# A change to a kernel

A Trainium2 kernel in raw Bass. Each change is traced through the code before it is run; then its result is given, and at the end why.

## The inputs

From the reference program:

~~~python
D_MODEL = 1024
BATCH = 1
SEQ = 256
DEPTH = 2
N_A = DEPTH // 2
N_B = DEPTH - N_A
PLE_DIM = 256
EPS = 1e-6
NEG = -1e30
BIG = 1e30
RET_HEADS = D_MODEL // 256
RET_QK_DIM = D_MODEL // RET_HEADS
RET_V_DIM = 2 * RET_QK_DIM
RET_QK_W = RET_HEADS * RET_QK_DIM
RET_V_W = RET_HEADS * RET_V_DIM
RET_CHUNK = 128
ROPE_BASE = 10000.0
NSA_DK = 128
NSA_DV = 128
NSA_W = 2 * D_MODEL
NSA_HEADS = NSA_W // NSA_DV
NSA_GROUPS = 4
NSA_HPG = NSA_HEADS // NSA_GROUPS
NSA_KV_W = NSA_GROUPS * NSA_DK
CMP_LEN = 32
CMP_STRIDE = 16
CMP_HIDDEN = 256
SEL_BLOCK = 64
N_SEL = 16
WIN = 512
Q_BLOCK = 128
DEPTH_2 = 1
CHUNK = 128
A_GROUPS = 8
A_GROUP_DIM = D_MODEL // A_GROUPS
A_WIDTH = A_GROUPS * A_GROUP_DIM
B_HEADS = 8
B_QK_DIM = 64
B_V_DIM = 2 * B_QK_DIM
B_QK_WIDTH = B_HEADS * 2 * B_QK_DIM
B_WIDTH = B_HEADS * B_V_DIM
ROPE_THETA = 10000.0
LN_EPS = 1e-5
RMS_EPS = 1e-5
DEEPNORM_ALPHA = (2 * DEPTH_2) ** 0.25
DEEPNORM_BETA = (8 * DEPTH_2) ** -0.25
IN_WIDTH = sum(IN_SIZES)
def setup_inputs(seed=0):
    out = dict(first_inputs(seed))
    for name, value in second_inputs(seed + 1).items():
        if name != "x":
            out[name + "_2"] = value
    return out
def setup_inputs(seed=0):
    import zlib
    import numpy as np
    out = dict(_drawn_inputs(seed))
    spreads = {}
    factors = {'ret_norm': 3.101,
     'ret_gn': 6.519,
     'kv_norm': 8.0,
     'cmp_pe_k': 8.0,
     'cmp_pe_v': 26.574,
     'nsa_norm': 8.0,
     'ple_norm': 24.772,
     'final_norm': 3.001,
     'a_ln_g_2': 8.0,
     'a_ln_b_2': 45.459,
     'a_b_s_2': 8.0,
     'b_lam_q1_2': 3.611,
     'b_lam_k1_2': 8.0,
     'b_lam_q2_2': 64.0,
     'b_lam_k2_2': 64.0,
     'b_subln_g_2': 31.88}
    for name, (base, spread) in spreads.items():
        noise = np.random.default_rng([zlib.crc32(name.encode()), seed]).standard_normal(out[name].shape)
        drawn = base * np.exp(spread * noise) if base else spread * noise
        out[name] = __import__('jax').numpy.asarray(drawn.astype(out[name].dtype))
    for name, factor in factors.items():
        out[name] = (out[name] * factor).astype(out[name].dtype)
    return out
~~~

## The kernel

This version passes the check below. Parts that the changes do not touch are left out, as marked.

~~~python
from contextlib import ExitStack
import numpy as np
import concourse.bass as bass
from concourse import mybir
F32 = mybir.dt.float32
F32R = mybir.dt.float32r
I32 = mybir.dt.int32
ALU = mybir.AluOpType
ACT = mybir.ActivationFunctionType
AX_X = mybir.AxisListType.X
P = 128
D = 1024
T = 256
MT = T // P
KD = D // P
# ... lines 16 to 21 left out
CMP_LEN, CMP_STRIDE, CMP_HID = 32, 16, 256
NCMP = (T - CMP_LEN) // CMP_STRIDE + 1
NBLK = NG * NCMP
# ... lines 25 to 40 left out
CH = 2048
MISC = 4
WARM = (4, 1)
HALF = 512
def shape_constants():
    f = np.float32
    part = np.arange(P)
    cols = {}
# ... lines 49 to 78 left out
class Plan:
# ... lines 80 to 89 left out
        self.blocks = {}
        self.opened = 0
    def block(self, name, chunks, orient, xt):
        self.blocks[name] = dict(chunks=chunks, orient=orient, xt=xt)
    def half(self, name, i, part, rows=False):
# ... lines 95 to 140 left out
    def raws(self):
# ... lines 142 to 144 left out
        at = 0
        for c, (_, _, ks, width, *_) in enumerate(self.chunks):
            if c < small:
                i, at = at // CH, at + len(ks) * width
# ... lines 149 to 196 left out
    for i, part in enumerate(["kc", "vc", "ks", "vs", "kw", "vw"]):
# ... lines 198 to 221 left out
def tensor_order(plan):
# ... lines 223 to 267 left out
    r("ks", [0])
    r("cmp_k", [0])
    r("ks", [1])
# ... lines 271 to 290 left out
    for g in range(NG):
# ... lines 292 to 295 left out
        for part in range(2):
            for hd in range(2 * part, 2 * part + 2):
                m("S", g, 1, hd)
                m("T", g, 1, hd)
            plan.half(fill[1][0], fill[1][1], part)
# ... lines 301 to 373 left out
    m("mT", 0)
    m("mT", 1)
    plan.half("wb1", 1, 1)
    r("wo0", [0])
    m("mT", 2)
    m("mT", 3)
    r("wo1", [0])
    for part in range(MT):
        plan.half("wo0", 1, part)
        plan.half("wo1", 1, part)
def xt_order():
# ... lines 385 to 397 left out
    o += [(n, j) for n in ("yaT", "obT", "mT") for j in range(4)]
    return {n: i for i, n in enumerate(o)}
def xt_needed(name, i, j):
# ... lines 401 to 412 left out
    if name in ("kc", "vc", "ks", "vs", "kw", "vw"):
# ... lines 414 to 426 left out
    if name.startswith("wo"):
        return ("mT", two)
    return ("norm", "fin", two)
def build(nc, w, consts, ret_consts, out):
    plan = Plan()
    weight_blocks(plan, w)
    tensor_order(plan)
    plan.slots(plan.chunk_no[("ks", 1)], plan.upto[("T", NG - 1, 1, HPG - 1)] + AHEAD)
# ... lines 435 to 437 left out
    with ExitStack() as ctx:
        def sb(name, shape, dt=F32):
            return ctx.enter_context(nc.sbuf_tensor(name, shape, dt))
        def sem(name):
            return ctx.enter_context(nc.semaphore(name))
        raw = [sb(f"raw{i}", [P, CH]) for i in range(RAW_SLOTS)]
        whi = [sb(f"whi{i}", [P, CH], F32R) for i in range(SPLIT_SLOTS)]
        wlo = [sb(f"wlo{i}", [P, CH], F32R) for i in range(SPLIT_SLOTS)]
        xhi = {s: sb(f"xhi{s}", [P, KD, T], F32R) for s in "ABC"}
        xlo = {s: sb(f"xlo{s}", [P, KD, T], F32R) for s in "ABC"}
        phi = sb("phi", [P, 2, T], F32R)
        plo = sb("plo", [P, 2, T], F32R)
        keysA_last = sb("keysA_last", [P, KEYS_A], F32R)
        h = sb("h", [P, MT, D])
# ... lines 452 to 454 left out
        head = sb("head", [P, P + KD])
        cbuf = sb("cbuf", [P, sum(const_w[k] for k in CONST_ORDER + list(COLUMNS))])
        cv, at = {"ident": head[:, 0:P], "ret": head[:, P:P + KD]}, 0
        for k in CONST_ORDER + list(COLUMNS):
            cv[k] = cbuf[:, at:at + const_w[k]]
            at += const_w[k]
        ident = cv["ident"]
        gains = sb("gains", [P, 2, D])
        gain = [gains[:, i] for i in range(2)]
        p_in = sb("p_in", [P, PLE // P, T])
# ... lines 465 to 471 stand in the diff
        ARENA = 15104
        arena = sb("arena", [P, ARENA])
        here = [0]
        regions = {}
        def carve(name, n, shape=None, start=None):
            a = here[0] if start is None else start
            here[0] = a + n
# ... lines 479 to 497 left out
        rc, at = {}, 0
        for k in RET_CONST_ORDER:
            rc[k] = rbuf[:, at:at + const_w[k]]
            at += const_w[k]
# ... lines 502 to 514 left out
        blk = [carve(f"blk{i}", CMP_LEN * NBLK) for i in range(2)]
# ... lines 516 to 518 left out
        for i, K in enumerate((P, T)):
# ... lines 520 to 523 left out
        keysA = [[(keysA7[:, 4 * lo + g] if 4 * lo + g < 7 else keysA_last[:]) for g in range(NG)] for lo in range(2)]
        keysB8 = wlo[SPLIT_SLOTS - 1][:].rearrange("p (g n) -> p g n", n=2 * P)
        keysB = [[keysB8[:, 4 * lo + g] for g in range(NG)] for lo in range(2)]
# ... lines 527 to 555 left out
        rot = sb("rot", [P, 2, MT, BQK // 2])
        posi = sb("posi", [P, MT], I32)
# ... lines 558 to 626 left out
        ob_copied = sem("ob_copied")
        normed_heads_ready = sem("normed_heads_ready")
        silu_zb_ready = sem("silu_zb_ready")
        gates_ready = sem("gates_ready")
        gates_used = sem("gates_used")
        merged_ready = sem("merged_ready")
        lam_ready = sem("lam_ready")
# ... lines 634 to 639 stand in the diff
        scaled = sem("scaled")
        branch_gates_ready = sem("branch_gates_ready")
        keys_hi_ready = sem("keys_hi_ready")
        keys_lo_ready = sem("keys_lo_ready")
        queries_hi_ready = sem("queries_hi_ready")
        vcmp_hi_ready = sem("vcmp_hi_ready")
        stack_zero = sem("stack_zero")
# ... lines 647 to 657 left out
        def bank(*name):
            return mps[(plan.misc_no[name] - shift) % MISC]
# ... lines 660 to 665 left out
            eng.wait_ge(misc_full[i % MISC], i // MISC + 1)
        def pair(name):
            return acc[plan.block_no[name] % 2]
        def block_wait(eng, name):
            eng.wait_ge(chunk_used, plan.done_at[name])
        nat_no = {n: i for i, n in enumerate(n for n in plan.block_no if plan.blocks[n]["orient"] == "nat")}
        def tile_wait(eng, name, m):
            if m == 0:
# ... lines 674 to 679 stand in the diff
            count = [0]
            def on(ins):
                count[0] += 1
                ins.then_inc(semaphore, 1)
                return semaphore, count[0]
            return on
        NORMS = ["ret", "ple0", "kv", "ple1", "fin"]
        ones = gains[:, 0, 0:P]
        def first_columns(k):
            at_ = k // 4 * T
            return bank("norm", "ret", k % 4)[:, at_:at_ + T]
# ... lines 691 to 696 left out
        def raw_part(c):
            i, at, _ = plan.raw[c]
            return raw[i][:, at:at + len(plan.chunks[c][2]) * plan.chunks[c][3]]
# ... lines 700 to 704 left out
        def _(sp):
            for m in range(MT):
                sp.dma_start(h[:, m], w["x"][0, m * P:m * P + P]).then_inc(x_in[m], 16)
            for c, (key, src, ks, width, *_) in enumerate(plan.chunks):
                if plan.raw_before[c] is not None:
                    sp.wait_ge(lo_done, plan.pieces_upto[plan.raw_before[c] + 1])
                n = len(ks) * width
# ... lines 712 to 725 left out
        def _(pool):
# ... lines 727 to 731 left out
            def load_gain(n):
                src, slot = broadcast[n]
                pool.dma_start(gain[slot], src.to_broadcast([P, D])).then_inc(gain_in[slot], 16)
# ... lines 735 to 756 left out
            for i, kv in enumerate("kv"):
# ... lines 758 to 765 left out
            for i, nm_ in enumerate(["b_lam_q1_2", "b_lam_k1_2", "b_lam_q2_2", "b_lam_k2_2"]):
# ... lines 767 to 786 left out
            for m in range(MT):
                rsqrt(ms[:, m:m + 1], rstd[:, m:m + 1], 1)
                if m == 0:
                    roots_done["out"] = pows[0]
                    pool.wait_ge(gain_in[0], 48)
                    for b in range(2):
                        pool.wait_ge(scaled, b + 1)
                        piece = h[:, 0, b * HALF:b * HALF + HALF]
                        nc.gpsimd.tensor_tensor(piece, piece, gain[0][:, b * HALF:b * HALF + HALF], ALU.add)\
                            .then_inc(first_rows_out, 1)
        @block.scalar
        def _(act):
            done = [0]
            xts = [0]
            def split_until(n):
                while done[0] < min(n, len(plan.chunks)):
# ... lines 803 to 806 left out
                    for piece in plan.pieces[c]:
                        nc.scalar.activation(whi[plan.slot[c]][:, piece], raw_part(c)[:, piece], ACT.Copy)\
# ... lines 809 to 820 left out
            def square(m, nb, piece=None):
                if piece is not None:
                    act.wait_ge(residual_piece, piece)
                if ssq_last:
                    act.wait_ge(*ssq_last.pop())
                ssq_last.append(ssq_on(nc.scalar.activation(
                    junk[:, 0:HALF], h[:, m, nb * HALF:nb * HALF + HALF], ACT.Square, scale=float(D) ** -0.5,
                    accum_out=ssq[:, m, nb:nb + 1])))
            def squares(first, nb):
                for m in range(MT):
                    square(m, nb, first + nb * MT + m + 1)
# ... lines 832 to 843 left out
            def norm_hi_pair(n, s, j):
                for k in (2 * j, 2 * j + 1):
                    ins = nc.scalar.activation(xhi[s][:, k], bank("norm", n, j)[:, (k % 2) * T:(k % 2) * T + T],
# ... lines 847 to 862 left out
            for m in range(MT):
                act.wait_ge(x_in[m], 16)
                for nb in range(2):
                    square(m, nb)
                split_until(len(FIRST_CUTS) + m)
            def y_hi(hd):
                act.wait_ge(const_in, 16)
                for j in range(2):
                    misc_wait(act, "onT", hd, j)
                    for f in range(2):
                        k = 4 * hd + 2 * j + f
                        ins = nc.scalar.activation(xhi["BC"[k // KD]][:, k % KD], bank("onT", hd, j)[:, f * T:f * T + T],
# ... lines 875 to 911 left out
            def ple_gate(n):
                act.wait_ge(root_done, roots_done[("ple0", "ple1", "fin")[n]])
                roots = (rstd, rstd, root_fin)[n]
                for i in range(2):
                    name = f"ple{n}_{i}"
                    split_until(plan.ahead(plan.upto[name], AHEAD if n else AHEAD - i))
                    for m in range(MT):
                        tile_wait(act, name, m)
# ... lines 920 to 943 left out
            def sparse_attention():
# ... lines 945 to 955 left out
                def hidden_T(i):
# ... lines 957 to 959 left out
                    else:
                        whole = bank("hidT", i)
# ... lines 962 to 1092 left out
            def second_block():
# ... lines 1094 to 1163 left out
                for st in plan.sched[start:]:
                    if st[0] == "chunk":
                        name, last = st[1], st[4]
# ... lines 1167 to 1194 left out
                for b in range(2):
                    piece = h[:, 0, b * HALF:b * HALF + HALF]
                    nc.scalar.activation(piece, piece, ACT.Copy, scale=rstd[:, 0:1]).then_inc(scaled, 1)
            second_block()
        @block.vector
        def _(dve):
# ... lines 1201 to 1206 left out
            def split_until(n):
                while done[0] < min(n, len(plan.chunks)):
                    c = done[0]
                    for i, piece in enumerate(plan.pieces[c]):
                        dve.wait_ge(hi_done, plan.pieces_upto[c] + i + 1)
                        nc.vector.tensor_tensor(wlo[plan.slot[c]][:, piece], raw_part(c)[:, piece],
                                                whi[plan.slot[c]][:, piece].bitcast(F32),
                                                ALU.subtract).then_inc(lo_done, 1)
                    done[0] += 1
            def link(ins):
                reached = step_on(ins)
                dve.wait_ge(*reached)
                return reached
# ... lines 1220 to 1267 left out
            def residual(names, n, s):
                for i, name in enumerate(names):
                    split_until(plan.ahead(plan.upto[name], AHEAD - i if n == "ple0" else AHEAD))
                    for m in range(MT):
                        tile_wait(dve, name, m)
                        piece = h[:, m, i * HALF:i * HALF + HALF]
# ... lines 1274 to 1279 left out
            def ple_add(n, norm):
                for i in range(2):
                    split_until(plan.ahead(plan.upto[f"ple{n}_{i}"], AHEAD - i if norm == "kv" else AHEAD))
                    dve.wait_ge(ple_emb_ready, 2 * n + 2 if n < 2 else 6)
                    for m in range(MT):
# ... lines 1285 to 1289 left out
                        piece = h[:, m, i * HALF:i * HALF + HALF]
# ... lines 1291 to 1389 left out
            def sparse_attention():
# ... lines 1391 to 1403 left out
                def blocks(i, name):
                    before_block(name)
                    pe_rows = cv[("pe_k", "pe_v")[i]]
                    dst = blk[i].rearrange("p (l g n) -> p l g n", l=CMP_LEN, g=NG)
                    for b in range(2):
                        ps = pair(name)[b]
                        whole = ps[:]
                        win = bass.AP(whole.tensor, whole.offset,
                                      [whole.ap[0], (1, CMP_LEN), (T, 2), (CMP_STRIDE, NCMP)])
                        add = pe_rows.unsqueeze(2).unsqueeze(3).to_broadcast([P, CMP_LEN, 2, NCMP])
                        ins = nc.vector.tensor_tensor(dst[:, :, 2 * b:2 * b + 2, :], win, add, ALU.add)
                    freed[name] = blk_on(ins)
                key_lo_on = signal(keys_lo_ready)
                def keys_lo(name, at_, n):
                    dve.wait_ge(keys_hi_ready, n)
                    for b in range(2):
                        src = pair(name)[b][:].rearrange("p (a t) -> p a t", a=2)
                        two = slice(2 * b, 2 * b + 2)
                        if b == 0:
                            nc.vector.tensor_tensor(keysA7[:, 4:6, at_:at_ + P], src[:, :, 0:P],
                                                    keysA7[:, 0:2, at_:at_ + P].bitcast(F32), ALU.subtract)
                        else:
                            for g in (2, 3):
                                nc.vector.tensor_tensor(keysA[1][g][:, at_:at_ + P], src[:, g - 2, 0:P],
                                                        keysA[0][g][:, at_:at_ + P].bitcast(F32), ALU.subtract)
                        ins = nc.vector.tensor_tensor(keysB8[:, 4 + 2 * b:6 + 2 * b, at_:at_ + P], src[:, :, P:T],
                                                      keysB8[:, two, at_:at_ + P].bitcast(F32), ALU.subtract)
                    freed[name] = key_lo_on(ins)
                def keys_lo_cmp():
                    dve.wait_ge(keys_hi_ready, 3)
                    for g in range(NG):
                        ins = nc.vector.tensor_tensor(keysA[1][g][:, 2 * P:KEYS_A],
                                                      bank("kcmp")[:, g * NCMP:g * NCMP + KCMP],
                                                      keysA[0][g][:, 2 * P:KEYS_A].bitcast(F32), ALU.subtract)
                    freed[("kcmp",)] = key_lo_on(ins)
                q_lo_on = signal(queries_ready)
                def queries_lo(g):
                    name = f"nsa_q{g}"
                    dve.wait_ge(queries_hi_ready, g + 1)
                    for b in range(2):
                        ins = nc.vector.tensor_tensor(q_lo[:, 2 * b:2 * b + 2],
                                                      pair(name)[b][:].rearrange("p (a t) -> p a t", a=2),
                                                      q_hi[:, 2 * b:2 * b + 2].bitcast(F32), ALU.subtract)
                    freed[name] = q_lo_on(ins)
                def rows_lo(j, g, s):
# ... lines 1449 to 1452 left out
                    for k in range(k0, k0 + KD // 2):
                        to = slice(m * P, m * P + P)
                        ins = nc.vector.scalar_tensor_tensor(
                            out=xlo[s][:, k, to], in0=bank("norm", "kv", j)[:, (k - k0) * P:(k - k0) * P + P],
                            scalar=cv[g][:, k:k + 1], in1=xhi[s][:, k, to].bitcast(F32),
                            op0=ALU.mult, op1=ALU.subtract)
# ... lines 1459 to 1467 left out
                blocks(0, "kc")
                cmp_lo(0)
                blocks(1, "vc")
                for j in range(2):
                    rows_lo(j, "nsa", "C")
                split_until(plan.ahead(plan.upto["ks"]))
                keys_lo("ks", 0, 1)
# ... lines 1475 to 1486 left out
                freed[("vcmp",)] = signal(compressed_ready)(nc.vector.tensor_tensor(
                    vcmp[64:96], bank("vcmp")[64:96, :], PTc[64:96].bitcast(F32), ALU.subtract))
                before_misc("bgT")
                freed[("bgT",)] = link(nc.vector.tensor_copy(
                    bgate[:], bank("bgT")[:, 0:MT * 3 * NH].rearrange("p (m i) -> p m i", m=MT)))
                for m in range(MT):
                    cg = bgate[:, m].rearrange("p (h i) -> p h i", i=3)[:, :, 0]
                    link(nc.vector.tensor_scalar(cg, cg, cv["cmp_any"][:, m:m + 1], None, ALU.mult))
                def scores(g, qt, heads=range(HPG)):
                    K = T if qt else P
                    mask = cv["causal"][:, T - K:T].rearrange("p (b k) -> p b k", k=P)
                    for hd in heads:
# ... lines 1499 to 1502 left out
                        else:
                            misc_wait(dve, "S", g, qt, hd)
                            ps = bank("S", g, qt, hd).unsqueeze(1)
                        for a in range(2):
                            j = 3 * hd + 1 + a
                            sc_on(nc.vector.tensor_tensor_reduce(
                                out=prob[qt][:, hd, a, 0:K].rearrange("p (b k) -> p b k", k=P),
                                in0=ps[:, :, a * P:a * P + P], in1=mask,
                                scale=-NSA_SCALE, scalar=3e38, op0=ALU.add, op1=ALU.min,
                                accum_out=nmax[qt][:, j:j + 1]))
                        reached = sc_on(nc.vector.tensor_tensor_reduce(
                            out=probc[qt][:, hd, 0:NCMP], in0=ps[:, 0, 2 * P:2 * P + NCMP],
                            in1=cv["cmp_mask"][:, qt * NCMP:(qt + 1) * NCMP],
                            scale=-NSA_SCALE, scalar=3e38, op0=ALU.add, op1=ALU.min,
# ... lines 1517 to 1520 left out
                def weigh(g, qt):
                    K = T if qt else P
                    dve.wait_ge(exps_done, (g * MT + qt + 1) * HPG)
                    link(nc.vector.reciprocal(rsc[qt], lsum[qt]))
                    link(nc.vector.tensor_tensor(rsc[qt], rsc[qt], bgate[:, qt, 3 * HPG * g:3 * HPG * (g + 1)],
# ... lines 1526 to 1528 left out
                    link(nc.vector.tensor_tensor(pc, pc, r[:, :, 0:1].to_broadcast([P, HPG, NCMP]), ALU.mult))
                    for i in (0, 2):
                        ins = nc.vector.tensor_copy(pcs[qt][:, :, i, 0:NCMP].bitcast(F32R), pc)
                    link(ins)
                    nc.vector.tensor_tensor(pcs[qt][:, :, 1, 0:NCMP].bitcast(F32R), pc, pcs[qt][:, :, 0, 0:NCMP],
                                            ALU.subtract)
# ... lines 1535 to 1537 left out
                def gated_g(g, qt):
# ... lines 1539 to 1541 left out
                    reached = yg_on(nc.vector.tensor_tensor(
                        y, bank("PV", g, qt)[:].rearrange("p (h q) -> p h q", h=HPG), y, ALU.mult))
# ... lines 1544 to 1569 left out
            def second_block():
                signal_final, centred_on = signal(h_final), signal(centred)
# ... lines 1572 to 1583 left out
                for m in range(MT):
                    signal_final(nc.vector.scalar_tensor_tensor(out=h[:, m], in0=h[:, m], scalar=root_fin[:, m:m + 1],
                                                                in1=gain[0], op0=ALU.mult, op1=ALU.mult))
# ... lines 1587 to 1589 left out
                link(nc.vector.tensor_copy(pos_f, posi[:]))
                for m in range(MT):
                    link(nc.vector.tensor_scalar(turns[0][:, m], cv["inv_freq"], pos_f[:, m:m + 1], None, ALU.mult))
                big = 1.5 * 2.0 ** 23
                link(nc.vector.tensor_scalar(turns[1], turns[0], 1.0 / (2 * np.pi), big, ALU.mult, ALU.add))
                link(nc.vector.tensor_scalar(turns[1], turns[1], -big, None, ALU.add))
                c1, c2 = 6.28125, 507.0 / 2 ** 18
                for c in (c1, c2, 2 * np.pi - c1 - c2):
                    link(nc.vector.scalar_tensor_tensor(out=turns[0], in0=turns[1], scalar=-c, in1=turns[0],
                                                        op0=ALU.mult, op1=ALU.add))
                trig_on(nc.vector.tensor_scalar(turns[2], turns[0], 3.1415925, -3.1415925, ALU.min, ALU.max))
                dve.wait_ge(spatial_in, 16)
                up = cv["upper"].unsqueeze(1).to_broadcast([P, AG, P])
                wsT_on(nc.vector.tensor_tensor(wsT, wsT, up, ALU.mult))
                for nb in range(2):
                    split_until(plan.ahead(plan.upto[f"va{nb}"]))
                    dve.wait_ge(gelu_va_ready, nb + 1)
# ... lines 1607 to 1613 stand in the diff
                    link(nc.vector.scalar_tensor_tensor(out=va[:, m], in0=va[:, m], scalar=aggr[:, m, 0:1],
                                                        in1=gain[1], op0=ALU.subtract, op1=ALU.mult))
                dve.wait_ge(*asked)
                dve.wait_ge(gain_in[0], 32)
                for m in range(MT):
                    va_on(nc.vector.scalar_tensor_tensor(out=va[:, m], in0=va[:, m], scalar=rstd[:, m:m + 1],
                                                         in1=gain[0], op0=ALU.mult, op1=ALU.add))
                dve.wait_ge(lam_in, 64)
                for i in range(2):
                    link(nc.vector.tensor_tensor(lamv[:, 2 * i], lamv[:, 2 * i], lamv[:, 2 * i + 1], ALU.mult))
                    ins = nc.vector.tensor_reduce(lams[:, i:i + 1], lamv[:, 2 * i], AX_X, ALU.add)
                    if i == 0:
                        link(ins)
                    else:
                        lam_on(ins)
                link(nc.vector.tensor_scalar(sub_gain, cv["sub_ln"], 1.0 - LAM_INIT, None, ALU.mult))
                split_until(plan.ahead(plan.upto["ua1"]))
                dve.wait_ge(trig_done, 2)
                link(nc.vector.tensor_tensor(turns[3], turns[3], turns[3], ALU.mult))
                link(nc.vector.tensor_scalar(rot[:, 0], turns[3], -2.0, 1.0, ALU.mult, ALU.add))
                for m in range(MT):
                    link(nc.vector.tensor_scalar(rot[:, :, m], rot[:, :, m], root_fin[:, m:m + 1], None, ALU.mult))
                for j in range(4):
                    before_misc("sa", j)
                    dve.wait_ge(ua_za_ready, j // 2 + 1)
                    for gg in range(2):
                        g = 2 * j + gg
                        y = ua[:, :, g * P:g * P + P]
                        ins = nc.vector.scalar_tensor_tensor(
                            out=y, in0=bank("sa", j)[:, gg * T:gg * T + T].rearrange("p (n c) -> p n c", n=MT),
                            scalar=cv["a_bs"][:, g:g + 1], in1=y, op0=ALU.add, op1=ALU.mult)
                    freed[("sa", j)] = ys_on(ins)
                for j in range(4):
                    before_misc("yaT", j)
                    freed[("yaT", j)] = lo_of(("yaT", j), xlo["B"][:, 2 * j:2 * j + 2, :],
                                              bank("yaT", j).rearrange("p (k t) -> p k t", k=2),
                                              xhi["B"][:, 2 * j:2 * j + 2, :])
                for i in range(2):
                    for which in range(2):
                        name = ("qh", "kh")[which] + str(i)
                        before_block(name)
                        for m in range(MT):
                            cosb = rot[:, 0, m].unsqueeze(1).to_broadcast([P, 16, BQK // 2])
                            sinb = rot[:, 1, m].unsqueeze(1).to_broadcast([P, 16, BQK // 2])
                            ps = pair(name)[m][:].rearrange("p (a b) -> p a b", b=BQK // 2)
                            nc.vector.tensor_tensor(turn1.rearrange("p (a b) -> p a b", b=BQK // 2), ps, cosb,
                                                    ALU.mult)
                            freed[name] = link(nc.vector.tensor_tensor(
# ... lines 1662 to 1665 left out
                            nc.vector.tensor_tensor(dst[:, :, 0], t1[:, :, 0], t2[:, :, 1], ALU.subtract)
                            dve.wait_ge(*qk_on(nc.vector.tensor_tensor(dst[:, :, 1], t1[:, :, 1], t2[:, :, 0],
                                                                       ALU.add)))
                dve.wait_ge(lam_done, 1)
                link(nc.vector.tensor_tensor(lams[:, 4:5], lams[:, 3:4], lams[:, 2:3], ALU.subtract))
                link(nc.vector.tensor_scalar(lams[:, 4:5], lams[:, 4:5], -LAM_INIT, None, ALU.add))
                def scores(hd, mp):
                    before_misc("D", hd, mp)
                    ps = bank("D", hd, mp)
                    for qt in range(2):
                        K = (qt + 1) * P
                        j = 2 * mp + qt
                        reached = d_on(nc.vector.tensor_tensor_reduce(
                            out=scores_of(hd, mp, qt), in0=ps[:, qt * P:qt * P + K], in1=cv["causal"][:, T - K:T],
                            scale=-B_SCALE, scalar=3e38, op0=ALU.add, op1=ALU.min,
                            accum_out=nm[hd % 2][:, j:j + 1]))
                    freed[("D", hd, mp)] = reached
                def combine(hd):
                    r = rl[hd % 2]
                    dve.wait_ge(diff_exps_done, hd + 1)
                    link(nc.vector.reciprocal(r, ls[hd % 2]))
                    link(nc.vector.tensor_scalar(r[:, 2:4], r[:, 2:4], lams[:, 4:5], None, ALU.mult))
                    for qt in range(2):
                        p0, p1 = scores_of(hd, 0, qt), scores_of(hd, 1, qt)
                        link(nc.vector.tensor_scalar(p1, p1, r[:, 2 + qt:3 + qt], None, ALU.mult))
                        ins = nc.vector.scalar_tensor_tensor(out=p0, in0=p0, scalar=r[:, qt:qt + 1], in1=p1,
                                                             op0=ALU.mult, op1=ALU.add)
                        link(ins) if qt == 0 else a_on(ins)
# ... lines 1694 to 1700 left out
                start = [i for i, st in enumerate(plan.sched) if st == ("misc", ("D", 0, 0))][0]
                for st in plan.sched[start:]:
                    if st[0] == "chunk":
                        name, last = st[1], st[4]
                        if not last or st[5:6] == (0,):
                            continue
                        if name[:2] == "wa":
                            g = gate_ready(name)
                            before_block(name)
                            cols = slice(int(name[2]) * HALF, int(name[2]) * HALF + HALF)
                            for m in range(MT):
                                ins = nc.vector.tensor_tensor(merged[:, m, cols], g[:, m * HALF:m * HALF + HALF],
                                                              pair(name)[m][:], ALU.mult)
                            freed[name] = gtu_on(ins)
                        elif name[:2] == "wb":
                            g = gate_ready(name)
                            cols = slice(int(name[2]) * HALF, int(name[2]) * HALF + HALF)
                            for m in range(MT):
                                tile_wait(dve, name, m)
                                gb = g[:, m * HALF:m * HALF + HALF]
                                freed[name] = link(nc.vector.tensor_tensor(gb, gb, pair(name)[m][:], ALU.mult))
                                m_on(nc.vector.tensor_tensor(merged[:, m, cols], merged[:, m, cols], gb, ALU.add))
                        continue
# ... lines 1724 to 1729 left out
                    elif kind == "ob":
                        split_until(plan.ahead(plan.upto[st[1]]))
                        dve.wait_ge(ob_copied, j + 1)
                        ps = bank("ob", j)
                        link(nc.vector.tensor_tensor(ps[:], ps[:], ob, ALU.mult))
                        freed[("ob", j)] = link(nc.vector.tensor_reduce(
                            ms4, ps[:].rearrange("p (a v) -> p a v", a=4), AX_X, ALU.add))
                        dve.wait_ge(*ask_pow(nc.vector.tensor_scalar(ms4, ms4, 1.0 / BV, EPS2, ALU.mult, ALU.add)))
# ... lines 1738 to 1745 left out
                    elif kind == "obT":
                        before_misc("obT", j)
                        two = slice(2 * j, 2 * j + 2)
# ... lines 1749 to 1751 left out
                        freed[("obT", j)] = xt_on(nc.vector.scalar_tensor_tensor(
                            out=xlo["C"][:, two, :], in0=bank("obT", j).rearrange("p (k t) -> p k t", k=2),
                            scalar=sub_gain, in1=xhi["C"][:, two, :].bitcast(F32), op0=ALU.mult, op1=ALU.subtract))
                    elif kind == "mT":
                        before_misc("mT", j)
                        freed[("mT", j)] = lo_of(("mT", j), xlo["B"][:, 2 * j:2 * j + 2, :],
                                                 bank("mT", j).rearrange("p (k t) -> p k t", k=2),
                                                 xhi["B"][:, 2 * j:2 * j + 2, :])
                def scaled_rows(m, b):
                    piece = h[:, m, b * HALF:b * HALF + HALF]
                    out_on(nc.vector.scalar_tensor_tensor(
                        out=piece, in0=piece, scalar=rstd[:, m:m + 1], in1=gain[0][:, b * HALF:b * HALF + HALF],
                        op0=ALU.mult, op1=ALU.add))
                split_until(len(plan.chunks))
# ... lines 1766 to 1780 stand in the diff
                for b in range(2):
                    scaled_rows(1, b)
            second_block()
        @block.tensor
        def _(pe):
            def operand(blk, k, m0, m1):
                s = blk["xt"]
                if s == "P":
                    return phi[:, k, m0:m1], plo[:, k, m0:m1]
# ... lines 1790 to 1795 stand in the diff
                c = plan.chunk_no[key]
                b = plan.block_no[name]
                if first and b >= 2:
                    pe.wait_ge(*freed[block_names[b - 2]])
                pe.wait_ge(lo_done, plan.pieces_upto[c] + 1)
                second_piece = len(ks) // 2 if len(plan.pieces[c]) == 2 else None
                n = len(ks) * width
                hi = whi[plan.slot[c]][:, 0:n].rearrange("p (k n) -> p k n", n=width)
# ... lines 1804 to 1809 stand in the diff
                            continue
                        o = ps[m][:, 0:cols]
                        if rows:
                            pe.wait_ge(operand_ready, xt_no["rows", m, i] + 1)
                            first = i == 0
                        for j, k in enumerate(ks):
                            if j == second_piece:
                                pe.wait_ge(lo_done, plan.pieces_upto[c + 1])
                            if m == 0 and not rows:
                                pe.wait_ge(operand_ready, xt_no[xt_needed(name, i, j)] + 1)
                            xh, xl = operand(blk, k, m * P, m * P + P)
                            nc.tensor.matmul(o, xh, hi[:, j, off:off + cols], start=first and j == 0, stop=False)
                            nc.tensor.matmul(o, xh, lo[:, j, off:off + cols], start=False, stop=False)
                            ins = nc.tensor.matmul(o, xl, hi[:, j, off:off + cols], start=False, stop=last and j == len(ks) - 1)
                        if last or m:
# ... lines 1825 to 1827 left out
                for j, k in enumerate(ks):
                    if part is not None and j // 2 != part:
                        continue
                    if j == second_piece:
                        pe.wait_ge(lo_done, plan.pieces_upto[c + 1])
                    if xt_needed(name, i, j) != needed:
                        needed = xt_needed(name, i, j)
                        pe.wait_ge(operand_ready, xt_no[needed] + 1)
# ... lines 1836 to 1841 stand in the diff
                            nc.tensor.matmul(o, xh, lo[:, j, off:off + cols], start=False, stop=False)
                            ins = nc.tensor.matmul(o, xl, hi[:, j, off:off + cols], start=False, stop=stop)
                    elif blk["orient"] == "tr":
                        xh, xl = operand(blk, k, 0, T)
                        for f in range(4):
                            o = ps[f // 2][:, (f % 2) * T:(f % 2) * T + T]
                            wh, wl = hi[:, j, f * P:f * P + P], lo[:, j, f * P:f * P + P]
                            s0 = start and f % 2 == 0
                            nc.tensor.matmul(o, wh, xh, start=s0, stop=False, skip_group_check=True)
                            nc.tensor.matmul(o, wh, xl, start=False, stop=False, skip_group_check=True)
                            ins = nc.tensor.matmul(o, wl, xh, start=False, stop=stop, skip_group_check=True)
                    elif blk["orient"] == "gate":
                        xh, xl = operand(blk, k, 0, T)
                        o = ps[0][0:cols, 0:T]
                        nc.tensor.matmul(o, hi[:, j], xh, start=start, stop=False)
                        nc.tensor.matmul(o, hi[:, j], xl, start=False, stop=False)
                        ins = nc.tensor.matmul(o, lo[:, j], xh, start=False, stop=stop)
                    else:
                        x = cmp_x(k // 16)[:, k % 16, 0:CMP_ROWS]
                        o = ps[0][0:CMP_ROWS, 0:CMP_HID]
                        nc.tensor.matmul(o, x, hi[:, j, :], start=start, stop=False)
                        ins = nc.tensor.matmul(o, x, lo[:, j, :], start=False, stop=stop)
                if part != 0:
                    ins.then_inc(chunk_used, 1)
            def transposes(dst, srcs):
                for i, (s, n) in enumerate(srcs):
                    ins = nc.tensor.transpose(dst[:, i * P:i * P + P], s, ident)
                return ins
            def misc(name):
                kind = name[0]
                ps = bank(*name)
# ... lines 1873 to 1875 left out
                if kind == "norm":
                    j = name[2]
                    if name[1] == "ret":
                        if j == 0:
                            pe.wait_ge(head_in, 16)
                            for m, ks in ((0, (0, 4, 1, 5, 2)), (1, (0, 4)), (0, (6, 3, 7)), (1, (1, 5, 2, 6, 3, 7))):
                                pe.wait_ge(x_in[m], 16)
                                for k in ks:
# ... lines 1884 to 1946 left out
                elif kind == "S":
# ... lines 1948 to 1950 left out
                    qs = slice(qt * P, qt * P + P)
# ... lines 1952 to 1996 left out
                elif kind in ("yaT", "mT"):
# ... lines 1998 to 2012 left out
                elif kind == "D":
# ... lines 2014 to 2017 left out
                    for qt in range(2):
                        for mp in range(2):
                            rows = slice(mp * BQK, mp * BQK + BQK)
                            ins = nc.tensor.matmul(bank("D", hd, mp)[:, qt * P:qt * P + (qt + 1) * P],
# ... lines 2022 to 2062 left out
def kernel(**inputs):
# ... lines 2064 to 2080 left out
    cols = {"ple0": ple_norm[0], "kv": inputs["kv_norm"], "nsa": inputs["nsa_norm"],
# ... lines 2082 to 2096 left out
~~~

## The check

Each version is built for the chip and then run in the instruction-level simulator with its race detector on. The run must end, and the outputs must be finite and agree with the reference within bounds. A version can fail by a data race, a semaphore race, a deadlock, NaN or inf, wrong values, a read of memory that it has not written, or a refusal by the build. The simulator fills memory that was never written with NaN and refuses most reads of bytes that still belong to an earlier tile. The race detector takes semaphore waits and drains, with what follows from them, as order. Queue order serves between TensorE's matmuls and transposes, except in the row-tile case below; on another engine it does not order a compute instruction's write after an earlier compute instruction's read, whatever the distance. It also counts as data races, when nothing orders them, two engines on one PSUM bank and 32-partition quadrant, reads included; two matmuls from different row tiles of one tiling mode into one bank and quadrant; and two Pool instructions in which different Q7 cores both read or both write the same 16 partitions, the cores being counted from each operand's start partition. A wait on an engine's compute instruction covers its earlier compute instructions. Most reads of SBUF or PSUM bytes last written under another tensor's name are refused, padding included.

## Change 1, to the kernel above

~~~diff
--- before.py
+++ after.py
@@ -465,7 +465,7 @@
         ssq = sb("ssq", [P, MT, 2])
         ms = sb("ms", [P, MT])
         rstd = sb("rstd", [P, MT])
-        stat = sb("stat", [P, 2, MT, 6])
+        stat = sb("stat", [P, 4, MT, 6])
         aggr = sb("aggr", [P, MT, 2])
         small = sb("small", [P, 160])
         neg_half = sb("neg_half", [P, 4])
@@ -634,6 +634,7 @@
         lam_done = sem("lam_done")
         first_rows_out = sem("first_rows_out")
         rows_out = sem("rows_out")
+        last_quarter = sem("last_quarter")
         power_set = sem("power_set")
         hid_zero = sem("hid_zero")
         centred = sem("centred")
@@ -674,6 +675,7 @@
                 eng.wait_ge(first_tile, nat_no[name] + 1)
             else:
                 block_wait(eng, name)
+        last_banks = (pair("wo1")[1][:, 0:T], bank("mT", 0)[:, 0:T])
         block_names, misc_names = list(plan.block_no), list(plan.misc_no)
         freed, roots_done = {}, {}
         def signal(semaphore):
@@ -1607,7 +1609,7 @@
                     for m in range(MT):
                         link(nc.vector.bn_stats(stat[:, nb, m], va[:, m, nb * HALF:nb * HALF + HALF]))
                 for m in range(MT):
-                    link(nc.vector.bn_aggr(aggr[:, m], stat[:, :, m, :]))
+                    link(nc.vector.bn_aggr(aggr[:, m], stat[:, 0:2, m, :]))
                 asked = ask_pow(nc.vector.tensor_scalar(ms[:], aggr[:, :, 1], EPS2, None, ALU.add))
                 dve.wait_ge(gain_in[1], 16)
                 for m in range(MT):
@@ -1766,15 +1768,27 @@
                 for m in range(MT):
                     for nb in range(2):
                         name = f"wo{nb}"
-                        tile_wait(dve, name, m)
-                        piece = h[:, m, nb * HALF:nb * HALF + HALF]
-                        freed[name] = link(nc.vector.tensor_tensor(piece, piece, pair(name)[m][:], ALU.add))
-                        link(nc.vector.bn_stats(stat[:, nb, m], piece))
+                        whole = m == 0 or nb == 0
+                        if whole:
+                            tile_wait(dve, name, m)
+                        for q in (2 * nb, 2 * nb + 1):
+                            if not whole:
+                                dve.wait_ge(last_quarter, q - 1)
+                            if q % 2 == 0 or not whole:
+                                n = HALF if whole else T
+                                piece = h[:, m, q * T:q * T + n]
+                                freed[name] = link(nc.vector.tensor_tensor(
+                                    piece, piece, pair(name)[m][:] if whole else last_banks[q - 2], ALU.add))
+                            link(nc.vector.bn_stats(stat[:, q, m], h[:, m, q * T:q * T + T]))
                     link(nc.vector.bn_aggr(aggr[:, m], stat[:, :, m, :]))
                     asked = ask_pow(nc.vector.tensor_scalar(ms[:, m:m + 1], aggr[:, m, 1:2], EPS2, None, ALU.add))
                     dve.wait_ge(gain_in[1], 32)
-                    centred_on(nc.vector.scalar_tensor_tensor(out=h[:, m], in0=h[:, m], scalar=aggr[:, m, 0:1],
-                                                              in1=gain[1], op0=ALU.subtract, op1=ALU.mult))
+                    for b in range(2):
+                        cols = slice(b * HALF, b * HALF + HALF)
+                        ins = nc.vector.scalar_tensor_tensor(out=h[:, m, cols], in0=h[:, m, cols],
+                                                             scalar=aggr[:, m, 0:1], in1=gain[1][:, cols],
+                                                             op0=ALU.subtract, op1=ALU.mult)
+                    centred_on(ins)
                 dve.wait_ge(centred, MT)
                 dve.wait_ge(*asked)
                 dve.wait_ge(gain_in[0], 48)
@@ -1790,6 +1804,12 @@
                 if len(s) == 2:
                     s, k = s[k // KD], k % KD
                 return xhi[s][:, k, m0:m1], xlo[s][:, k, m0:m1]
+            def last_rows(q, j, k, hi, lo, start, stop):
+                xh, xl = operand(plan.blocks["wo1"], k, P, T)
+                o, at = last_banks[q], slice(q * T, q * T + T)
+                nc.tensor.matmul(o, xh, hi[:, j, at], start=start, stop=False)
+                nc.tensor.matmul(o, xh, lo[:, j, at], start=False, stop=False)
+                return nc.tensor.matmul(o, xl, hi[:, j, at], start=False, stop=stop)
             def chunk(name, i, first, last, part=None, rows=False):
                 blk = plan.blocks[name]
                 key, _, ks, width, off, cols, _ = blk["chunks"][i]
@@ -1804,6 +1824,12 @@
                 lo = wlo[plan.slot[c]][:, 0:n].rearrange("p (k n) -> p k n", n=width)
                 ps = acc[b % 2]
                 ins = None
+                if name == "wo1" and last and part == 1:
+                    for q in range(2):
+                        for j, k in enumerate(ks):
+                            ins = last_rows(q, j, k, hi, lo, False, j == len(ks) - 1)
+                        ins.then_inc(last_quarter, 1)
+                    return
                 if blk["orient"] == "nat" and (last or rows):
                     for m in range(MT):
                         if part not in (None, m):
@@ -1836,6 +1862,12 @@
                     start, stop = first and j == 0, last and j == len(ks) - 1
                     if blk["orient"] == "nat":
                         for m in range(MT):
+                            if name == "wo1" and m == 1:
+                                if start:
+                                    pe.wait_ge(*freed[("mT", 0)])
+                                for q in range(2):
+                                    ins = last_rows(q, j, k, hi, lo, start, False)
+                                continue
                             xh, xl = operand(blk, k, m * P, m * P + P)
                             o = ps[m][:, 0:cols]
                             nc.tensor.matmul(o, xh, hi[:, j, off:off + cols], start=start, stop=False)
~~~

### Trace

1. The hunks, in order.
 - `stat` grows from `[P, 2, MT, 6]` to `[P, 4, MT, 6]`: 24 to 48 fp32 per partition, 96 bytes more.
 - New semaphore `last_quarter`.
 - `last_banks`: columns 0:256 of `pair("wo1")[1]` and of `bank("mT", 0)`.
 - The normalisation of `va` aggregates `stat[:, 0:2, m, :]`.
 - The final DVE loop works in 256-column quarters; for m=1, nb=1 it waits on `last_quarter`; centring is two instructions with one signal.
 - `last_rows` on PE: three matmuls per quarter.
 - An early-return branch in `chunk` for `wo1`, last, part 1.
 - The earlier `wo1` chunk sends m=1 through `last_rows`, with a wait on `freed[("mT", 0)]`.

2. `stat`. Does the earlier user read the two new groups, unwritten at that time? It writes `stat[:, nb, m]` for nb 0 and 1 and reads `stat[:, 0:2, m, :]`, so no. The final loop writes q = 0, 1, 2, 3 for each m before `bn_aggr(aggr[:, m], stat[:, :, m, :])`. All four groups are written under the name `stat`, and each `bn_stats` is inside `link`, which waits on the instruction. Each group has 256 elements, so the four equal counts combine to the mean and variance of 1024. Any other user of `stat` would be in lines left out.

3. `last_banks` is evaluated eagerly, after `bank` and `pair` are defined. It needs `plan.block_no`, `plan.misc_no`, `acc`, `mps` and `shift`. The plan is filled by `tensor_order(plan)` before the context. The definitions of the banks and of `shift` are in lines left out around `def bank`; nothing printed puts `shift` later. A bank is sliced up to column 512 elsewhere (`(k % 2) * T + T`), so 0:256 is in bounds.

4. Who else holds the second bank? The last misc items are mT 0, 1, 2, 3, in that order. `MISC = 4` and `bank` takes the number modulo 4, so the four lie in four different banks, and no misc follows mT 3. Only the transposes of mT 0, the ACT read for `xhi["B"]` and the DVE read for `xlo["B"]` touch this bank late in the kernel.

5. Does one wait on `freed[("mT", 0)]` cover both readers? It is the signal of `lo_of`, a DVE subtraction that also reads `xhi["B"][:, 0:2, :]`, which ACT writes from the same bank. The body of `lo_of` is left out, but DVE must have waited for the ACT write in order to read those bytes. PE's wait on DVE's signal therefore carries the ACT read with it. The vector block is traced before the tensor block, so the key exists when PE code is built.

6. Can that wait deadlock? It stands at the first k of `r("wo1", [0])`. There PE has already met `operand_ready` for `xt_needed("wo1", ...)`, which returns `("mT", two)`, the operands made from mT. DVE handles mT 0 before it adds any result of `wo`, and PE issues mT 0 before `wo1`. No cycle arises.

7. First chunk, hand run. `wo1` has eight k in two chunks; with 2048 columns per slot that is four k of 512 columns, so `off` is 0 and `cols` is 512. At j=0, m=0 writes `ps[0]` with start. At m=1, q=0 writes `pair("wo1")[1][:, 0:256]` from `hi[:, 0, 0:256]` with start; q=1 writes the mT 0 bank from columns 256:512 with start. The Trainium skill's PSUM page says a first matmul clears the bits of the whole bank over its quadrants. The two quarters lie in different banks, so neither clears the other's bits. Columns 256:512 of `pair("wo1")[1]` are no longer written.
 At j=1..3 start is false and the products add. After the loop `ins` is q=1's last matmul and takes the one `chunk_used` increment, as one per chunk before.
 The left operand is `operand(blocks["wo1"], k, P, T)`, columns 128:256, the same as m=1 had.

8. First use of the acc bank: `if first and b >= 2` waits on `freed[block_names[b - 2]]`, above the new code, so `wb1`'s last reads are covered when `wo1` starts.

9. Last chunk. The order is wo0 part 0, wo1 part 0, wo0 part 1, wo1 part 1. Part 0 of `wo1` takes the old branch for m=0. Part 1 takes the new branch: q=0, j=0..3 without start, stop at j=3, increment to 1; q=1 likewise, increment to 2.
 Does the branch lose waits? It has no `second_piece` wait and no `operand_ready` wait. The wait `lo_done, plan.pieces_upto[c] + 1` is above it. In part 0 of the same chunk m == 0, so both the second-piece wait and the operand waits ran on PE earlier in its queue. PE passed them before part 1, so bytes of `hi`, `lo`, `xhi`, `xlo` are complete. Closed by `if m == 0 and not rows` in part 0.

10. The early return drops the final `chunk_used` increment. Who needs it? The m=1 `tile_wait` on `wo1` did, and it is now guarded by `whole`, false at m=1, nb=1. `tile_wait("wo0", 1)` needs `done_at["wo0"]`, reached by wo0 part 1, which precedes. Slot reuse cannot need it, because no chunk follows. `first_tile` for `wo1` still comes from part 0. Waits in left-out ACT and SP lines are not visible, but nothing printed waits for `done_at["wo1"]`.

11. DVE, hand run. m=0, nb=0: wait, q=0 adds 512 columns from `pair("wo0")[0]` and takes statistics of 0:256; q=1 skips the add and takes 256:512. nb=1 does the same at 512 with q 2 and 3. m=1, nb=0 is whole. m=1, nb=1: q=2 waits `last_quarter` 1 and adds `last_banks[0]` to `h[:, 1, 512:768]`; q=3 waits 2 and adds `last_banks[1]` to 768:1024. Shapes are 256 on both sides, and only one input is in PSUM.
 One engine makes both increments, in matmul order: the TensorE page has matmuls complete in program order. Hence value 1 can only mean quarter 0.

12. Bank conflict? While DVE reads `pair("wo1")[1]` at value 1, PE may write quarter 1. That is the mT 0 bank, a separate bank. While DVE reads m=0 of `wo1`, PE writes wo0's tile 1 and later `last_banks`, again other banks. After value 2 PE writes nothing more in the printed schedule.

13. Centring: `for b in range(2)` makes two in-place instructions on disjoint halves, and only the second signals `centred`. A wait on it covers the earlier one by the check's rule. Both read `aggr`, completed through `link`; `gain[1]` is covered by `dve.wait_ge(gain_in[1], 32)`. The count remains MT, matching `dve.wait_ge(centred, MT)`. The earlier statistics reads of `h` are linked, so the overwrite is ordered.

14. Weighing. No fault was found. The riskiest access is the write of quarter 1 into the mT 0 bank, closed by `pe.wait_ge(*freed[("mT", 0)])` and by the absence of a later misc item. The remaining risk sits in left-out lines: another use of `stat`, or a wait on the dropped increment. The forecast is that the version passes.

Verdict before the run: it passes the check (chance of passing: 88 in 100).

### Result

The version passed the check. It also gave the right result on a Trainium2 chip.

## Why change 1 passed

A near version read memory that it had not written, or went out of bounds:

~~~text
RuntimeError: Attempt to read data for sbuf tensor stat (id: 34) accessed memory that's partially uninitialized
~~~

From that version to this one:

~~~diff
--- before.py
+++ after.py
@@ -676,4 +676,5 @@
             else:
                 block_wait(eng, name)
+        last_banks = (pair("wo1")[1][:, 0:T], bank("mT", 0)[:, 0:T])
         block_names, misc_names = list(plan.block_no), list(plan.misc_no)
         freed, roots_done = {}, {}
@@ -1609,5 +1610,5 @@
                         link(nc.vector.bn_stats(stat[:, nb, m], va[:, m, nb * HALF:nb * HALF + HALF]))
                 for m in range(MT):
-                    link(nc.vector.bn_aggr(aggr[:, m], stat[:, :, m, :]))
+                    link(nc.vector.bn_aggr(aggr[:, m], stat[:, 0:2, m, :]))
                 asked = ask_pow(nc.vector.tensor_scalar(ms[:], aggr[:, :, 1], EPS2, None, ALU.add))
                 dve.wait_ge(gain_in[1], 16)
@@ -1778,5 +1779,5 @@
                                 piece = h[:, m, q * T:q * T + n]
                                 freed[name] = link(nc.vector.tensor_tensor(
-                                    piece, piece, pair(name)[m][:, (q % 2) * T:(q % 2) * T + n], ALU.add))
+                                    piece, piece, pair(name)[m][:] if whole else last_banks[q - 2], ALU.add))
                             link(nc.vector.bn_stats(stat[:, q, m], h[:, m, q * T:q * T + T]))
                     link(nc.vector.bn_aggr(aggr[:, m], stat[:, :, m, :]))
@@ -1804,4 +1805,10 @@
                     s, k = s[k // KD], k % KD
                 return xhi[s][:, k, m0:m1], xlo[s][:, k, m0:m1]
+            def last_rows(q, j, k, hi, lo, start, stop):
+                xh, xl = operand(plan.blocks["wo1"], k, P, T)
+                o, at = last_banks[q], slice(q * T, q * T + T)
+                nc.tensor.matmul(o, xh, hi[:, j, at], start=start, stop=False)
+                nc.tensor.matmul(o, xh, lo[:, j, at], start=False, stop=False)
+                return nc.tensor.matmul(o, xl, hi[:, j, at], start=False, stop=stop)
             def chunk(name, i, first, last, part=None, rows=False):
                 blk = plan.blocks[name]
@@ -1820,12 +1827,6 @@
                 if name == "wo1" and last and part == 1:
                     for q in range(2):
-                        o, at = ps[1][:, q * T:q * T + T], q * T
                         for j, k in enumerate(ks):
-                            xh, xl = operand(blk, k, P, T)
-                            stop = j == len(ks) - 1
-                            nc.tensor.matmul(o, xh, hi[:, j, at:at + T], start=False, stop=False, skip_group_check=True)
-                            nc.tensor.matmul(o, xh, lo[:, j, at:at + T], start=False, stop=False, skip_group_check=True)
-                            ins = nc.tensor.matmul(o, xl, hi[:, j, at:at + T], start=False, stop=stop,
-                                                   skip_group_check=True)
+                            ins = last_rows(q, j, k, hi, lo, False, j == len(ks) - 1)
                         ins.then_inc(last_quarter, 1)
                     return
@@ -1862,4 +1863,10 @@
                     if blk["orient"] == "nat":
                         for m in range(MT):
+                            if name == "wo1" and m == 1:
+                                if start:
+                                    pe.wait_ge(*freed[("mT", 0)])
+                                for q in range(2):
+                                    ins = last_rows(q, j, k, hi, lo, start, False)
+                                continue
                             xh, xl = operand(blk, k, m * P, m * P + P)
                             o = ps[m][:, 0:cols]
~~~

The easiest place to break was the shared buffer `stat`. It now holds four groups per row tile, but the `va` normalisation fills only `stat[:, nb, m]` for nb 0 and 1. The line that keeps it right is `bn_aggr(aggr[:, m], stat[:, 0:2, m, :])`. The near version kept `stat[:, :, m, :]` there, so groups 2 and 3 were read before the final loop's `bn_stats(stat[:, q, m], ...)` had written them. Its message names `stat` and "partially uninitialized" memory. The message does not name the instruction, but this aggregation is the only line touching `stat` whose use of it differs between the two versions, and with it changed the run passed. The rule is the check's refusal of reads of unwritten memory.

The second risk is a PSUM bank conflict. DVE adds quarter 0 once `last_quarter` reaches 1, while PE goes on with quarter 1. The PSUM page makes a PE write and a DVE read in one bank and quadrant a collision. Here `last_banks` puts quarter 1 in `bank("mT", 0)`, and `pe.wait_ge(*freed[("mT", 0)])` orders its first write after that bank's readers. The near version kept both quarters in `ps[1]`. Its run stopped at `stat` and does not show that conflict (not run).

Starting both quarters is sound too: each `start` clears its own bank only.

The trace in hindsight. The forecast was right. Step 2 decided the uninitialised-read question, and steps 7 and 12 the two-bank question. Step 5 inferred from DVE's read of `xhi["B"]` that the unprinted `lo_of` waits for ACT. Step 7's four k per chunk and `off` of 0, and step 8's naming of `wb1` as the block two before `wo1`, also rest on left-out lines. Step 10 could not see every possible waiter on the dropped `chunk_used` increment. The simulator pass settles, for that run, that no unseen wait needed the increment, that no other user read unwritten `stat` groups, and that the reuse of the mT 0 bank was ordered. The correct result on the chip is a separate observation.

To carry over. When a shared statistics buffer gains groups for one user, check that every other reader slices only the groups it has written. When a consumer starts on part of a matmul result early, check that the remaining matmuls write another PSUM bank and that this bank's earlier readers are waited for.
